# A change to a kernel

A Trainium2 kernel in raw Bass. Each change is traced through the code before it is run; then its result is given, and at the end why.

## The inputs

From the reference program:

~~~python
D_MODEL = 1024
BATCH = 1
SEQ = 256
DEPTH = 1
GRID_W = 64
CTX_LEN = 256
D_MIX = D_MODEL
D_FOURIER = D_MIX // 4
FOURIER_GROUPS = 4
D_FG = D_FOURIER // FOURIER_GROUPS
HEAD_DIM = 64
NA_HEADS = (D_MIX // 2) // HEAD_DIM
D_NA = NA_HEADS * HEAD_DIM
D_CONV = D_MIX - D_FOURIER - D_NA
CONV_WIDTH = 3
D_IN_PROJ = D_FOURIER + 3 * D_NA + 3 * D_CONV
NA_KH = 8
NA_KW = 16
NA_QB = 16
NA_KB = 32
N_GROUPS = 4
EXPERTS_PER_GROUP = 8
N_EXPERTS = N_GROUPS * EXPERTS_PER_GROUP
TOP_K = 2
D_EXPERT = 512
EPS = 1e-6
NEG_INF = -1e30
DEPTH_2 = 2
N_MIXERS = 4
D_FF = 2816
NORM_EPS = 1e-6
GN_EPS = 1e-5
ROPE_THETA = 10000.0
Q_BLOCK = 128
NEG_INF_2 = -1e30
A_HEADS = 16
A_HEAD_DIM = 64
A_PATTERNS = ((128, 1), (512, 4), (2048, 16))
A_GROUPS = len(A_PATTERNS)
A_WIDTH = A_GROUPS * A_HEADS * A_HEAD_DIM
B_HEADS = 16
B_NOPE = 64
B_ROPE = 32
B_QK = B_NOPE + B_ROPE
B_VDIM = 64
B_Q_RANK = 384
B_KV_RANK = 256
C_HEADS = 8
C_KDIM = 128
C_VDIM = 256
C_CHUNK = 128
D_WIDTH = 1024
LRU_C = 8.0
def setup_inputs(seed=0):
    out = dict(first_inputs(seed))
    for name, value in second_inputs(seed + 1).items():
        if name != "x":
            out[name + "_2"] = value
    return out
def setup_inputs(seed=0):
    import zlib
    import numpy as np
    out = dict(_drawn_inputs(seed))
    spreads = {}
    factors = {'rpb': 8.0,
     'b_rg': 8.0,
     'b_re': 5.021,
     'a_q_gain_2': 6.367,
     'a_k_gain_2': 6.363,
     'b_q_a_gain_2': 7.284,
     'b_kv_a_gain_2': 4.251,
     'b_q_gain_2': 8.0,
     'b_k_gain_2': 7.244}
    for name, (base, spread) in spreads.items():
        noise = np.random.default_rng([zlib.crc32(name.encode()), seed]).standard_normal(out[name].shape)
        drawn = base * np.exp(spread * noise) if base else spread * noise
        out[name] = __import__('jax').numpy.asarray(drawn.astype(out[name].dtype))
    for name, factor in factors.items():
        out[name] = (out[name] * factor).astype(out[name].dtype)
    return out
~~~

## The kernel

This version passes the check below. Parts that the changes do not touch are left out, as marked.

~~~python
import math
from contextlib import ExitStack
import numpy as np
import concourse.bass as bass
from concourse import mybir
ALU = mybir.AluOpType
ACT = mybir.ActivationFunctionType
AX = mybir.AxisListType
f32 = mybir.dt.float32
f32r = mybir.dt.float32r
i32 = mybir.dt.int32
D = 1024
KT = D // 128
T = 256
NT = T // 128
# ... lines 16 to 20 left out
GROUPS = 3
AD = 64
AW = GROUPS * 128
B_NOPE, B_ROPE, B_QK, B_V = 64, 32, 96, 64
B_QR, B_KVR = 384, 256
B_IN = B_QR + B_KVR + B_ROPE
SLOT = 3072
# ... lines 28 to 35 stand in the diff
FAR = -1e30
SR = 2048
R_SLOTS = 5
RING_SLOTS, N_EARLY = 16, 18
# ... lines 40 to 42 left out
PAIR_STEPS = EXPERTS // 2
ROUNDS = T // CAP
# ... lines 45 to 55 left out
    for _ in range(count):
# ... lines 57 to 60 left out
class Chain:
    def __init__(self, eng, sem, base=0):
        self.eng, self.sem, self.base, self.n = eng, sem, base, 0
    def add(self, ins):
        ins.then_inc(self.sem, 1)
        self.n += 1
    def wait(self):
        self.eng.wait_ge(self.sem, self.base + self.n)
# ... lines 69 to 71 left out
def norm_and_transpose(nc, M, n, kind, banks, late):
    X, SS, RS, GC, XH, XL = M.X, M.SS, M.RS, M.GC, M.XH, M.XL
    TRB = [M.PS[:, b, :] for b in banks]
    g0 = KT * n
    after_ffn = n in M.ffn_before
    between = not after_ffn or kind == "latent"
    a, p, v, e = nc.scalar, nc.gpsimd, nc.vector, nc.tensor
    rows = M.rows_before[n]
    def turn(n4):
        t, q, _ = halves(n4)
# ... lines 82 to 85 left out
        for k in range(4 * q, 4 * q + 4):
            m = e.transpose(TRB[k // 2][:, T * (k % 2) + 128 * t:T * (k % 2) + 128 * t + 128],
# ... lines 88 to 101 stand in the diff
        at_least(a, M.squared, NT * (n - 1) + t)
        a.activation(M.JUNK[:], X[:, t], ACT.Square, scale=D ** -0.5, accum_out=SS[:, t:t + 1]).then_inc(M.squared, 1)
# ... lines 104 to 136 left out
    def pool():
        for t in range(NT if n else 0):
            r = RS[:, t:t + 1]
            p.wait_ge(M.squared, NT * (n - 1) + t + 1)
            p.tensor_scalar(r, SS[:, t:t + 1], 1.0, EPS, ALU.mult, ALU.add).then_inc(M.rstd, 1)
            p.wait_ge(M.rstd, 4 * (n - 1) + 2 * t + 1)
            p.tensor_tensor(r, r, M.HF[:, 0:1], ALU.pow).then_inc(M.rstd, 1)
        for t in range(NT):
            if n:
                r = RS[:, t:t + 1]
                p.wait_ge(M.rstd, 4 * (n - 1) + 2 * t + 2)
# ... lines 148 to 150 left out
            if kind == "ffn":
                p.tensor_scalar(M.ROW_SCALE[:, t], M.ID[:], 0.0, r, ALU.mult, ALU.add).then_inc(M.rows_made, 1)
# ... lines 153 to 193 left out
def ffn(nc, M, n_norm, f, w_in, w_out, raw_free):
    XH, XL, X, PS, s = M.XH, M.XL, M.X, M.PS, M.ffn
# ... lines 196 to 202 left out
    a, v, e, sp = nc.scalar, nc.vector, nc.tensor, nc.sync
# ... lines 204 to 261 left out
        def hidden(j, i, first=False):
# ... lines 263 to 272 left out
        def chunk(j, i, first=False, further=True):
# ... lines 274 to 278 left out
        chunk(0, 0, first=True)
# ... lines 280 to 292 left out
    def add(n4):
        t, _, cols = halves(n4)
        v.wait_ge(s.y_done, 4 * f + n4 + 1)
        v.scalar_tensor_tensor(X[:, t, cols], Y[:, n4], 0.5, X[:, t, cols], ALU.mult, ALU.add).then_inc(M.x_ready, 1)
    M.add.append(add)
    M.y_done.append((s.y_done, 4 * f + 4))
    def pe():
        def turn_row():
            e.wait_ge(M.rows_made, M.rows_before[n_norm] + NT)
# ... lines 302 to 304 left out
        def gate_up(j, i, first=False, between=None):
# ... lines 306 to 322 left out
        def down(j, i, first=False, last=False):
            e.wait_ge(s.dn_lo[j], i + (u0 + 2))
            e.wait_ge(s.hh_done[j] if last else s.hl_done[j], i + (u0 + 1))
            for n4 in range(4):
                t, _, cols = halves(n4)
# ... lines 328 to 341 left out
        gate_up(0, 0, first=True)
        gate_up(1, 0, between=turn_row)
        down(0, 0, first=True)
# ... lines 345 to 351 left out
def dilated(nc, M, n_norm, w_in, w_out, raw_free):
    s, t_ = M.dil, M.att
    PS = M.PS
    FB = [PS[:, 0, :], PS[:, 1, :]]
# ... lines 356 to 364 stand in the diff
    SPLIT_ROWS = 6
    OTH, OTL = (M.RR[:, SPLIT_ROWS * T * n:SPLIT_ROWS * T * (n + 1)].rearrange("p (k t) -> p k t", k=SPLIT_ROWS) for n in range(2))
    EARLY, LATE = (0, 5), (5, KT)
    stat = lambda which, h, t: which[2 * t + h]
# ... lines 369 to 375 stand in the diff
        c = 3 * j + q
        return c % 2, i * 3 + c // 2
# ... lines 378 to 383 left out
    def high(i, j, q):
        slot, u = chunk(i, j, q)
        a.wait_ge(s.w_in[slot], u * 48 + 48)
        a.activation(M.HI[:, slot], M.RAW[:, slot], ACT.Copy).then_inc(s.w_hi[slot], 1)
# ... lines 388 to 392 left out
    def project(i, j, q, t, ks=range(KT), first=False, between=None):
        slot, u = chunk(i, j, q)
        if ks[0] == 0:
            if t == 0:
                e.wait_ge(s.w_lo[slot], u + 1)
            at_least(e, s.fb_free, i * 12 + (6 * j + 2 * q + t - 1))
        first = first and q == 0 and t == 0
        def each(k, low):
            for n, (x, w) in enumerate([(M.XL, M.HI)] if low else [(M.XH, M.HI), (M.XH, M.LO)]):
                yield (FB[t][:, 0:AW], x[:, k, 128 * t:128 * t + 128], part(w, slot)[:, k].rearrange("p g n -> p (g n)"),
                       k == 0 and n == 0 and not low, k == KT - 1 and low)
        if first:
            m = as_it_comes(e, M, n_norm, ks, each)
        for k in () if first else ks:
            for n, (x, w) in enumerate([(M.XL, M.HI), (M.XH, M.LO), (M.XH, M.HI)]):
                m = e.matmul(FB[t][:, 0:AW], x[:, k, 128 * t:128 * t + 128],
                             part(w, slot)[:, k].rearrange("p g n -> p (g n)"),
                             start=(k == 0 and n == 0), stop=(k == KT - 1 and n == 2))
            if between and k == 1:
                between()
        if ks[-1] == KT - 1:
# ... lines 414 to 423 stand in the diff
        at_least(v, s.nr, i * 28 + (14 * j + 7 * q))
        n.add(v.tensor_tensor(SQ[:], QK[:, q], QK[:, q], ALU.mult))
        n.wait()
        n.add(v.tensor_reduce(M.SSH[:, 12 * q:12 * q + 12], SQ[:].rearrange("p t (h d) -> p (t h) d", d=AD),
                              axis=AX.X, op=ALU.add))
# ... lines 429 to 453 left out
    def turn(i, j, q):
        e.wait_ge(s.nr, i * 28 + (14 * j + 7 * q + 7))
        for t in range(NT):
# ... lines 457 to 463 stand in the diff
    def turn_out(i, j, q):
        for t in range(NT):
            a.wait_ge(s.qt_full, i * 8 + (4 * j + 2 * q + t + 1))
            a.activation((QT, KTT)[q][:, j, :, 128 * t:128 * t + 128],
# ... lines 468 to 477 stand in the diff
        for g in range(GROUPS):
            for h in range(2):
# ... lines 480 to 498 stand in the diff
        for h in range(2):
            a.wait_ge(t_.sc_read, softmax_of(i, j, t, h) + 1)
            a.activation(SC[h][t], SC[h][t], ACT.Exp, bias=stat(M.NM, h, t), scale=-1.0,
                         accum_out=stat(M.SM, h, t)).then_inc(t_.exp_done, 1)
    def divided(i, j, t):
        for h in range(2):
            n = softmax_of(i, j, t, h)
            v.wait_ge(t_.exp_done, n + 1)
# ... lines 507 to 556 stand in the diff
        for r in range(3):
            k = 3 * slot + r
            sp.dma_start(M.RAW[:, slot, D * r:D * r + D], w_out[128 * k:128 * k + 128, :]).then_inc(s.w_in[slot], 16)
    def high_out(slot, lo=0, hi=3):
        at = slice(D * lo, D * hi)
        a.wait_ge(s.w_in[slot], 13 * 48)
        a.activation(M.HI[:, slot, at], M.RAW[:, slot, at], ACT.Copy).then_inc(s.w_hi[slot], 1)
    def low_out(slot, lo=0, hi=3):
        at = slice(D * lo, D * hi)
# ... lines 566 to 589 left out
    def act():
        def body(i, j, bi, bj, following, first=False):
# ... lines 592 to 604 left out
            if not first:
                turned_out(bi, bj, 1)
            project_out(i, j, 1, 1)
            if following:
# ... lines 609 to 616 stand in the diff
            turn_out(i, j, 0)
            turn_out(i, j, 1)
        body(0, 0, 0, 0, (0, 1), first=True)
# ... lines 620 to 625 left out
        project_out(LAST, 1, 2, 1)
        exponent(LAST, 1, 0)
        high_out(1, 0, 1)
        exponent(LAST, 1, 1)
# ... lines 630 to 637 stand in the diff
    def pool():
        for j in range(2):
# ... lines 640 to 646 left out
        def body(i, j, bi, bj, following, first=False):
# ... lines 648 to 668 left out
        body(0, 0, 0, 0, (0, 1), first=True)
# ... lines 670 to 683 left out
    def pe():
        def body(i, j, bi, bj, first=False):
            if not first:
                scores_first(bi, bj)
# ... lines 688 to 694 stand in the diff
            if not first:
                weighted(bi, bj, 0)
                turn_weights(bi, bj, 1)
# ... lines 698 to 707 stand in the diff
            project(i, j, 2, 1, ks=range(4, KT))
        def out(n, ks):
            q, t = divmod(n, 2)
            for k in ks:
                tokens = slice(128 * t, 128 * t + 128)
                if k < SPLIT_ROWS:
                    at = slice(D * (k % 3) + 512 * q, D * (k % 3) + 512 * q + 512)
                    for c, (o, w) in enumerate([(OTH, M.HI), (OTH, M.LO), (OTL, M.HI)]):
                        m = e.matmul(PS[:, n, :], o[:, k, tokens], w[:, k // 3, at], start=k == 0 and c == 0, stop=False)
                else:
                    m = e.matmul(PS[:, n, :], M.OT[:, k, tokens], M.R[:, D * k + 512 * q:D * k + 512 * q + 512],
                                 start=False, stop=k == KT - 1)
            return m
        body(0, 0, 0, 0, first=True)
# ... lines 722 to 725 left out
        i, j = LAST, 1
        scores_first(i, j)
        e.wait_ge(t_.o_free, OUTS + PAIRS - 1)
        e.wait_ge(s.fb_free, 6 * PAIRS)
# ... lines 730 to 738 stand in the diff
            out(n, range(6, 7))
        weighted(i, j, 0)
        turn_weights(i, j, 1)
# ... lines 742 to 751 stand in the diff
            out(n, range(6, 7))
        e.wait_ge(t_.o_free, OUTS + PAIRS)
# ... lines 754 to 758 left out
    def first_high(late):
# ... lines 760 to 762 left out
        a.activation(part(M.HI, 0)[:, lo:hi], part(M.RAW, 0)[:, lo:hi], ACT.Copy).then_inc(s.w_hi[0] if late else M.mix.xh, 1)
# ... lines 764 to 770 left out
def add_output(M, s, v, n4, y):
    t, _, cols = halves(n4)
    v.wait_ge(s.y_done, n4 + 1)
    v.tensor_tensor(M.X[:, t, cols], y, M.X[:, t, cols], ALU.add).then_inc(M.x_ready, 1)
def latent(nc, M, n_norm, w_in, w_q_up, w_kv_up, w_out, raw_free):
    s, t_ = M.lat, M.att
    PS = M.PS
    C, CT, PRE, SQ, SWAP, QR, QKT, V = M.b_C, M.b_CT, M.b_PRE, M.b_SQ, M.b_SWAP, M.b_QR, M.b_QKT, M.b_V
    KPE, KA, KB = M.b_KPE, M.b_KA, M.b_KB
    v, a, e, sp, p = nc.vector, nc.scalar, nc.tensor, nc.sync, nc.gpsimd
# ... lines 781 to 790 left out
    TB = [PS[:, b, :] for b in (4, 7)]
    SCORES = [[PS[:, 2 + h, 0:128], PS[:, 2 + h, 128:384]] for h in range(2)]
# ... lines 793 to 799 stand in the diff
    stat = lambda which, h, t: which[2 * h + t]
    def softmax_of(m, h, t):
        return SOFTMAXES + 4 * m + 2 * h + t
    turned = lambda m: KEYS_DONE + 6 * m + 3
# ... lines 804 to 808 left out
    def high(c):
        a.wait_ge(s.w_in[c], 48 * 13 + 16)
        a.activation(down_chunk(M.HI, c), down_chunk(M.RAW, c), ACT.Copy).then_inc(s.w_hi[c], 1)
# ... lines 812 to 855 left out
    def keys_out(m):
# ... lines 857 to 860 left out
        a.activation(PRE[:, :, 2:4, 0:B_NOPE], KVB[:, :, :, 0:B_NOPE], ACT.Copy).then_inc(s.squares, 1)
# ... lines 862 to 897 left out
    def scale(m):
# ... lines 899 to 930 left out
    def shifted(m):
        for h in range(2):
            if m:
                v.wait_ge(t_.pt_full, FILLS + 2 * (m - 1) + h + 1)
            for t in range(NT):
                v.wait_ge(t_.sc_full, softmax_of(m, h, 1) + 1)
                v.sem_inc(M.passed, 1)
                v.tensor_tensor_reduce(out=SC[h][t], in0=SCORES[h][t], in1=M.MASK[:, MASK_B[t]:MASK_B[t] + 128 * (t + 1)],
                                       scale=-(B_QK ** -0.5), scalar=3.0e38, op0=ALU.add, op1=ALU.min,
# ... lines 940 to 953 left out
    def turn_weights(m):
        for h in range(2):
            e.wait_ge(t_.p_ready, softmax_of(m, h, 1) + 1)
            if h == 1 and m < LAST:
                e.wait_ge(s.qt_done, 2 * (m + 1) + 2)
            if m:
                e.wait_ge(t_.pt_done, FILLS + 2 * (m - 1) + h + 1)
            for n, (t, col) in enumerate(((0, 0), (1, 0), (1, 128))):
                x = e.transpose(M.PTB[h][:, 128 * n:128 * n + 128], SC[h][t][:, col:col + 128], M.ID[:])
            x.then_inc(t_.pt_full, 1)
# ... lines 964 to 969 left out
    def weighted(m):
        e.wait_ge(t_.o_free, OUTS + m)
        e.wait_ge(t_.pt_done, FILLS + 2 * m + 2)
        for n, (t, kt) in enumerate(((0, 0), (1, 0), (1, 1))):
            for h in range(2):
                x = e.matmul(M.OB[64 * h:64 * h + 64, 128 * t:128 * t + 128], V[:, m % 4, kt, h],
                             PT[h][:, 128 * n:128 * n + 128], start=n < 2, stop=n != 1)
        x.then_inc(t_.pv_done, 1)
# ... lines 978 to 1010 left out
    def act():
# ... lines 1012 to 1020 left out
        for k in range(5):
            a.wait_ge(s.ct_full, min(2 * (k // 2) + 2, 5))
            a.activation(CT[:, k], CTB[k // 2][:, T * (k % 2):T * (k % 2) + T], ACT.Copy,
                         scale=M.GC[:, GC_BA + k:GC_BA + k + 1]).then_inc(s.ct_done, 1)
# ... lines 1025 to 1085 left out
    def pe():
# ... lines 1087 to 1117 left out
        def out(n, ks):
            q, t = divmod(n, 2)
            for k in ks:
                e.wait_ge(t_.o_free, OUTS + k + 1)
                tokens, cols = slice(128 * t, 128 * t + 128), slice(512 * q, 512 * q + 512)
                if k < SPLIT_ROWS:
                    e.wait_ge(s.w_lo[0], MIX_LOADS + 2 + k)
                    for c, (o, w) in enumerate([(M.XH, M.HI), (M.XH, M.LO), (M.XL, M.HI)]):
                        x = e.matmul(YB[n], o[:, k, tokens], row_of(w, k)[:, cols], start=k == 0 and c == 0, stop=False)
                else:
                    x = e.matmul(YB[n], M.OT[:, k, tokens], wo_at(k)[:, cols], start=False, stop=k == KT - 1)
            return x
# ... lines 1130 to 1146 left out
        e.wait_ge(s.nr, added(LAST))
        e.wait_ge(s.squares, 4 * LAST + 1)
# ... lines 1149 to 1154 left out
        e.wait_ge(s.squares, 4 * LAST + 4)
        out(1, range(0, 5))
        weighted(LAST - 1)
        e.wait_ge(s.qt_done, 2 * LAST + 2)
# ... lines 1159 to 1162 left out
        e.wait_ge(t_.sc_read, softmax_of(LAST, 0, 1) + 1)
# ... lines 1164 to 1175 left out
def rope_tables(nc, M):
# ... lines 1177 to 1181 left out
    ANG, TURNS, CS = M.r_ANG, M.r_TURNS, M.r_CS
    NF = 48
    def dve():
        n = Chain(v, s.ch)
        v.wait_ge(M.small_in, M.n_small)
# ... lines 1187 to 1193 stand in the diff
            n.add(v.tensor_scalar(tr, ANG[:], 1 / two_pi, quarter, ALU.mult, ALU.add))
            n.wait()
# ... lines 1196 to 1229 left out
def conditioning(nc, M, w_ada, b_ada):
    e, a, v, sp, s = nc.tensor, nc.scalar, nc.vector, nc.sync, M.ada
# ... lines 1232 to 1234 left out
        at = 9 * g + (m - 1) % 9 if g else n
        return at % R_SLOTS, at // R_SLOTS
    def load(n):
# ... lines 1238 to 1240 left out
        dst = M.R[:, SR * slot:SR * slot + SR]
        if m == 0:
            sp.dma_start(dst[0:1], b_ada[:, SR * g:SR * g + SR]).then_inc(s.r_in[slot], 16)
        else:
            sp.dma_start(dst, w_ada[128 * (m - 1):128 * m, SR * g:SR * g + SR]).then_inc(s.r_in[slot], 16)
# ... lines 1246 to 1272 left out
    def bias_row(g):
# ... lines 1274 to 1276 left out
        bias = M.R[0:1, SR * slot:SR * slot + SR]
# ... lines 1278 to 1304 left out
def first_mixer(nc, M, A, rope_act, rope_dve):
    e, a, v, sp, p, s = nc.tensor, nc.scalar, nc.vector, nc.sync, nc.gpsimd, M.mix
    PS = M.PS
    TRB = [PS[:, b, :] for b in (6, 7, 2, 3)]
    FB = [PS[:, 4, :], PS[:, 5, :]]
    load, product, weighted_rows, bias_row, partition_sums, rows_out, turn_rows, columns_out = conditioning(nc, M, A["w_ada"], A["b_ada"])
# ... lines 1311 to 1316 left out
    SIDES = [(lambda k: M.XH[:, k], lambda k: M.XL[:, k]), (lambda k: CXP(M.HI, k), lambda k: CXP(M.LO, k))]
# ... lines 1318 to 1322 left out
    USES = list(uses())
# ... lines 1324 to 1327 left out
    SCORES, OB = [PS[:, 2, :], PS[:, 3, :]], PS[:, 0, 0:T]
    SC = lambda n, h: M.SPLIT[:, (8192, 11264)[n % 2] + 512 * h:(8192, 11264)[n % 2] + 512 * h + 512]
    PT = lambda h: (M.m_PT, M.MR[:, 0])[h]
    stat = lambda which, n, h: which[2 * (n % 2) + h]
    t_ = M.att
# ... lines 1333 to 1382 left out
        for g0 in range(KT):
            p.dma_start(M.N2[16 * g0:16 * g0 + 16], A["gains"][:, GC_N2 + g0:GC_N2 + g0 + 1]
                        .rearrange("(p k) a -> p (k a)", k=KT), allow_slow_non_contiguous=True).then_inc(M.moe.rows_in, 16)
        for g, first, dst in ((1, 2, M.SH2), (2, 0, M.MSC[:, 2])):
# ... lines 1387 to 1439 left out
        def turned_out(n):
            for h in range(2):
                a.wait_ge(t_.pt_full, 2 * n + h + 1)
                at_least(a, t_.pv_done, 2 * n + h - 1)
                a.activation(PT(h), M.PTB[h], ACT.Copy).then_inc(t_.pt_done, 1)
# ... lines 1445 to 1557 left out
        for col in (0, T + 1):
# ... lines 1559 to 1646 left out
        def turn_weights(n):
            for h in range(2):
                e.wait_ge(t_.p_ready, 2 * n + h + 1)
                at_least(e, t_.pt_done, 2 * n + h - 1)
                for kt in range(4):
                    mm = e.transpose(M.PTB[h][:, 128 * kt:128 * kt + 128], SC(n, h)[:, 128 * kt:128 * kt + 128], M.ID[:])
                mm.then_inc(t_.pt_full, 1)
        def weighted(n):
            pr, t = divmod(n, 2)
            if n == 0:
                e.wait_ge(M.ada.mr, 12)
            if t == 0:
                at_least(e, t_.o_free, pr)
            e.wait_ge(t_.pt_done, 2 * n + 2)
            for kt in range(4):
                for h in range(2):
                    mm = e.matmul(OB[64 * h:64 * h + 64, 128 * t:128 * t + 128],
                                  M.V0[:, kt, 128 * pr + 64 * h:128 * pr + 64 * h + 64], PT(h)[:, 128 * kt:128 * kt + 128],
                                  start=kt == 0, stop=kt == 3)
                    if kt == 3:
                        mm.then_inc(t_.pv_done, 1)
# ... lines 1668 to 1783 left out
def experts(nc, M, A):
    e, a, v, sp, p, s = nc.tensor, nc.scalar, nc.vector, nc.sync, nc.gpsimd, M.moe
    PS, XN = M.PS, M.XN
    TRB = [PS[:, b, :] for b in (6, 7, 2, 3)]
# ... lines 1788 to 2116 left out
    sync2, act2, dve2, pe2, _ = passes(PAIR_STEPS, ROUNDS * PAIR_STEPS)
# ... lines 2118 to 2164 left out
    def dve():
# ... lines 2166 to 2177 left out
        by_tile = lambda ap: ap.rearrange("p (t n) -> p t n", t=NT)
# ... lines 2179 to 2202 left out
        step(v.tensor_reduce(M.GW, GE, axis=AX.X, op=ALU.add))
# ... lines 2204 to 2216 left out
        M.counts_from = 6 + n.n
# ... lines 2218 to 2251 left out
def program(nc, A, out):
    with ExitStack() as c:
        M = Names()
        def sb(name, shape, dtype=f32):
            return c.enter_context(nc.sbuf_tensor(name, shape, dtype))
# ... lines 2257 to 2262 left out
        M.X = sb("X", [128, NT, D])
        M.ID = sb("ID", [128, 128])
        M.GC = sb("GC", [128, N_GC])
        with nc.sbuf_tensor("XH_SLOT", [128, SR], f32) as M.XH_SLOT:
            pass
        M.XH = sb("XH", [128, KT, T], f32r)
        with nc.sbuf_tensor("SPARE", [128, 3072], f32) as M.SPARE:
            pass
        M.XL, M.HH, M.HL = sb("XL", [128, KT, T], f32r), sb("HH", [128, 2, T], f32r), sb("HL", [128, 2, T], f32r)
        M.RAW = sb("RAW", [128, 2, SLOT])
        with nc.sbuf_tensor("SPLIT", [128, 4 * SLOT], f32) as M.SPLIT:
            pass
        M.HI, M.LO = sb("HI", [128, 2, SLOT], f32r), sb("LO", [128, 2, SLOT], f32r)
# ... lines 2276 to 2279 left out
        M.R = sb("R", [128, 11776])
        M.MASK = sb("MASK", [128, N_MASK])
# ... lines 2282 to 2288 stand in the diff
        M.NM, M.SM, M.RC = ([stats[:, 4 * n + b:4 * n + b + 1] for b in range(4)] for n in range(3))
        M.FLAG = sb("FLAG", [1, 1], i32)
        ARENA = 12544
        arena = sb("ARENA", [128, ARENA])
        end = [0]
        def carve(*shape, at=None):
            n = math.prod(shape)
            start = end[0] if at is None else at
            end[0] = start + n
            assert end[0] <= ARENA
            ap = arena[:, start:start + n]
            if len(shape) == 2:
                return ap.rearrange("p (a b) -> p a b", a=shape[0])
            if len(shape) == 3:
                return ap.rearrange("p (a b c) -> p a b c", a=shape[0], b=shape[1])
            if len(shape) == 4:
                return ap.rearrange("p (a b c d) -> p a b c d", a=shape[0], b=shape[1], c=shape[2])
            return ap
        M.WF = carve(2, FH, at=11268)
        M.MC, M.CRAW = carve(96), carve(KT, 2)
        M.CS = M.SPARE[:, 2048:2048 + 32 * KT].rearrange("p (k n) -> p k n", k=KT)
        M.MSC, M.SH2, M.ONES = carve(3, KT), carve(KT), carve(128)
        M.N2 = carve(KT)
        M.WR, M.BR = carve(KT, N_GROUPS + EXPERTS), carve(N_GROUPS + EXPERTS)
        M.DFT = M.MASK[:, 0:1280]
        M.UPPER, M.IOTA, M.DESC = M.MASK[:, 1280:1408], M.MASK[:, 1408:1472], M.MASK[:, 1472:1504]
        M.MR = M.R[:, R_SLOTS * SR:R_SLOTS * SR + 1536].rearrange("p (g n) -> p g n", g=3)
        tm = carve(4, T, at=0)
        M.TM = [tm[:, k] for k in range(4)]
        M.JUNK1 = carve(D)
        M.r_ANG, M.r_TURNS, M.r_CS = carve(NT, 48), carve(2, NT, 48), carve(2, NT, 48)
        M.QT0, M.KT0, M.V0 = carve(4, T, at=0), carve(4, 2 * T), carve(4, 512)
        M.FT, M.BT, M.CT0, M.HT0 = carve(2, T), carve(2, T), carve(2, T), carve(2, T)
        M.XN, M.CX = carve(NT, D), carve(NT, D)
        M.mix_XN = M.XN
        M.mix_OT = carve(KT, T, at=7168)
        M.ACC = carve(SR, at=7168)
        M.FA, M.m_PT, M.CHP = carve(2, 512, at=9216), carve(512), carve(2, T + 2)
        M.FOT = carve(512, at=5120)
        M.G2B, M.G1B = carve(D, at=0), carve(D, at=6144)
        M.TMPX = [carve(512, at=2048), carve(512)]
        beside = [M.RAW[:, n // 2, SR + 512 * (n % 2):SR + 512 * (n % 2) + 512] for n in range(4)]
        M.BIAS = beside
        M.BIASZ = M.RAW[:, :, SR:].rearrange("p a (b n) -> p a b n", b=2)[:, :, :, T:]
        M.moe_XN = carve(NT, D, at=1024)
        M.XT2 = carve(KT, T)
        M.XNF = carve(NT, D, at=3072)
        M.XG, M.SGM, M.HM, M.HT, M.YS = carve(KT, 128), carve(512), carve(512), carve(512), carve(D)
        M.OH, M.SW = carve(2, NT, 128), carve(2)
        M.KEY, M.CW = carve(NT, KEYS), carve(NT, KEYS)
        M.SLOT14, M.SLOT18 = carve(SR), arena[:, 6656:6656 + SR]
        M.NFR, M.m_JUNK = M.R[:, 3 * SR:3 * SR + D], M.SLOT14[:, 0:D]
        M.CNT = carve(1)[0:1]
        M.LG = carve(NT * (N_GROUPS + EXPERTS), at=5120)
        M.GE, M.OHG, M.T4 = carve(8), carve(8), carve(8)
        M.EM, M.T32, M.OH1, M.OH2 = carve(64), carve(64), carve(64), carve(64)
        M.MX, M.PK, M.ED, M.GW, M.P1, M.P2 = carve(6), carve(2), carve(2), carve(2), carve(2), carve(2)
        M.WRS, M.BALL, M.BROW = carve(KT, N_GROUPS + EXPERTS, at=5632), carve(N_GROUPS + EXPERTS), carve(N_GROUPS + EXPERTS)
        M.SC2 = carve(KT)
        ot = carve(KT, T, at=0)
# ... lines 2349 to 2356 stand in the diff
        M.a_QK, M.a_SQ, M.a_QR = carve(2, NT, AW), carve(NT, AW), carve(2, NT, AW)
        M.a_QT, M.a_KT, M.a_V = carve(2, GROUPS, T), carve(2, GROUPS, T), carve(2, NT, AW)
        M.b_C, M.b_CT = carve(NT, B_IN, at=base), carve(5, T)
        M.b_PRE, M.b_SQ, M.b_QR = carve(NT, 4, B_QK), carve(NT, 4, B_QK), carve(NT, 4, B_QK)
        M.b_QKT, M.b_WO = carve(4, T)[0:B_QK], carve(D)
        M.b_V = arena[:, end[0]:end[0] + 4 * NT * 2 * B_V].rearrange("p (m t h d) -> p m t h d", m=4, t=NT, h=2)
        carve(4 * NT * 2 * B_V)
        after_b_V = end[0]
        M.GS, M.ROW_SCALE, M.ROW = carve(2, 2 * T, at=5120), carve(NT, 128), carve(T)
        M.SG, M.H = carve(2, T), carve(2, T)
        end[0] = after_b_V
        M.b_SWAP, M.b_KPE, M.b_KA, M.b_KB = carve(NT, 2, B_ROPE), carve(NT, B_ROPE), carve(NT, B_ROPE), carve(NT, B_ROPE)
        M.PS = c.enter_context(nc.psum_tensor("PS", [128, 8, 512], f32))
        M.TRB = M.PTB = [M.PS[:, 6, :], M.PS[:, 7, :]]
        M.OB = M.PS[:, 5, 0:T]
        (M.x_ready, M.squared, M.turned, M.xh_done, M.xl_done, M.rstd, M.rows_made, M.small_in) = \
            sems("", "x_ready squared turned xh_done xl_done rstd rows_made small_in")
        M.small2, M.ones_set, M.out_written = sems("", "small2 ones_set out_written")
        M.late_in = sem("late_in")
        M.att = Names()
        (M.att.sc_full, M.att.sc_read, M.att.exp_done, M.att.recip, M.att.p_ready, M.att.pt_full, M.att.pt_done, M.att.pv_done) = \
            sems("t_", "sc_full sc_read exp_done recip p_ready pt_full pt_done pv_done")
        M.att.o_free, = sems("t_", "o_free")
        M.ffn = Names()
        M.ffn.y_done, = sems("f_", "y_done")
        (M.ffn.gu_in, M.ffn.dn_in, M.ffn.gu_hi, M.ffn.gu_lo, M.ffn.dn_hi, M.ffn.dn_lo, M.ffn.gu_used, M.ffn.dn_used) = \
# ... lines 2383 to 2385 left out
        (M.dil.y_done, M.dil.wo_in, M.dil.fb_full, M.dil.fb_free, M.dil.nr, M.dil.rs, M.dil.qt_full, M.dil.qt_done) = \
            sems("a_", "y_done wo_in fb_full fb_free nr rs qt_full qt_done")
# ... lines 2388 to 2401 left out
        (M.mix.xl, M.mix.fb_full, M.mix.fb_free, M.mix.fo_full, M.mix.fo_done, M.mix.zeroed, M.mix.y_done, M.mix.xu) = \
            sems("m_", "xl fb_full fb_free fo_full fo_done zeroed y_done xu")
# ... lines 2404 to 2412 left out
        M.moe.fin, M.moe.keys, M.moe.rows_in = sems("e_", "fin keys rows_in")
# ... lines 2414 to 2416 left out
        (M.steps.cm_done, M.steps.yh_done, M.steps.yl_done, M.steps.y_done, M.steps.sc_full, M.steps.acc) = \
            sems("s_", "cm_done yh_done yl_done y_done sc_full acc")
# ... lines 2419 to 2470 left out
        def _(sp):
            mixer[0]()
            moe[0]()
            for n, (sync, *_) in enumerate(phases):
# ... lines 2475 to 2481 stand in the diff
                sp.dma_start(out[128 * t:128 * t + 128, cols], M.X[:, t, cols]).then_inc(M.out_written, 16)
            sp.wait_ge(M.out_written, 64)
        @block.scalar
        def _(a):
            a.dma_start(M.X[:], A["x"].rearrange("(t p) n -> p t n", p=128)).then_inc(M.mix.x_in, 16)
# ... lines 2487 to 2492 left out
        def _(p):
# ... lines 2494 to 2504 left out
        def _(v):
# ... lines 2506 to 2512 left out
            for n, (_, _, _, _, _, norm, dve, _, _) in enumerate(phases):
                norm()
                if n == 1:
                    v.wait_ge(M.small2, 80)
# ... lines 2517 to 2520 left out
        def _(e):
# ... lines 2522 to 2529 left out
def kernel(**inputs):
    import concourse.bacc as bacc
    from concourse.bass_utils import run_bass_kernel_spmd
    given = {name: np.asarray(value) for name, value in inputs.items()}
    def columns(vector):
        return vector.reshape(-1, 128).T
    def on_all(row):
        return np.broadcast_to(row, (128, row.shape[-1]))
    def two(name):
        return given[name].reshape(given[name].shape[1:])
    zero_or_far = lambda ok: np.where(ok, 0.0, FAR).astype(np.float32)
    q, k = np.arange(T)[:, None], np.arange(T)[None, :]
# ... lines 2542 to 2548 stand in the diff
    angle256 = 2 * np.pi * ((n256[:, None] * n256[None, :]) % T) / T
    both = lambda m: np.kron(np.eye(2), m)
    tiles = lambda m: m.reshape(NT, 128, T).transpose(1, 0, 2).reshape(128, NT * T)
# ... lines 2552 to 2555 left out
    row, col = n256 // 64, n256 % 64
    start = np.clip(col - 8, 0, 64 - 16)[:, None]
    inside = (col[None, :] >= start) & (col[None, :] < start + 16)
    bias = two("rpb")[:, row[None, :] - row[:, None] + 7, np.clip(col[None, :] - col[:, None] + 15, 0, 30)]
    bias = np.where(inside[None], bias, np.float32(FAR))
    A = dict(
        x=given["x"][0], ctx=given["ctx"][0],
        conditions=np.stack([given["c"][0], given["c_ctx"]], axis=-1).reshape(KT, 128, 2).transpose(1, 0, 2),
        w_ada=two("w_ada"), b_ada=given["b_ada"], w_in=two("w_in"), w_fourier=two("w_fourier"), w_out=two("w_out"),
# ... lines 2565 to 2571 stand in the diff
        identity=np.eye(128, dtype=np.float32), constants=constants.astype(np.float32), mask=mask,
        ffn_w_in=given["ffn_w_in_2"], ffn_w_out=given["ffn_w_out_2"], a_w_in=two("a_w_in_2"), a_w_out=two("a_w_out_2"),
# ... lines 2574 to 2583 left out
~~~

## The check

Each version is built for the chip and then run in the instruction-level simulator with its race detector on. The run must end, and the outputs must be finite and agree with the reference within bounds. A version can fail by a data race, a semaphore race, a deadlock, NaN or inf, wrong values, a read of memory that it has not written, or a refusal by the build. The simulator fills memory that was never written with NaN and refuses most reads of bytes that still belong to an earlier tile.

## Change 1, to the kernel above

~~~diff
--- before.py
+++ after.py
@@ -28,8 +28,8 @@
 MIX_LOADS = 5
 N_USES = 14
 LOADS = 12
-MASK_A = [0, 384]
-MASK_B = [1152, 1280]
+MASK_A = [0, 512]
+MASK_B = [1024, 1152]
 N_MASK = 1536
 GC_N1, GC_N2, GC_BA, GC_CONV = 48, 56, 64, 69
 N_GC = 75
@@ -88,14 +88,19 @@
                             X[:, t, 128 * k:128 * k + 128], M.ID[:])
             if t and k % 2:
                 m.then_inc(M.turned, 1)
+    def by_tile(ap):
+        return ap.rearrange("p (e r) -> p e r", e=NT)
+    def tokens(k):
+        at = TRB[k // 2][:, T * (k % 2):T * (k % 2) + T]
+        return at.rearrange("p (r e) -> p e r", e=NT) if kind == "dilated" else by_tile(at)
     def high(k):
         a.wait_ge(M.turned, 4 * n + k // 2 + 1)
-        a.activation(XH[:, k], TRB[k // 2][:, T * (k % 2):T * (k % 2) + T], ACT.Copy,
+        a.activation(by_tile(XH[:, k]), tokens(k), ACT.Copy,
                      scale=GC[:, g0 + k:g0 + k + 1]).then_inc(M.xh_done, 1)
     def low(k):
         v.wait_ge(M.xh_done, KT * n + 2 * (k // 2) + 2)
-        v.scalar_tensor_tensor(XL[:, k], TRB[k // 2][:, T * (k % 2):T * (k % 2) + T],
-                               GC[:, g0 + k:g0 + k + 1], XH[:, k].bitcast(f32),
+        v.scalar_tensor_tensor(by_tile(XL[:, k]), tokens(k),
+                               GC[:, g0 + k:g0 + k + 1], by_tile(XH[:, k].bitcast(f32)),
                                ALU.mult, ALU.subtract).then_inc(M.xl_done, 1)
     def square(t):
         a.wait_ge(M.x_ready, 4 * n + t + 3)
@@ -356,9 +361,9 @@
     QK, SQ, QR, QT, KTT, V = M.a_QK, M.a_SQ, M.a_QR, M.a_QT, M.a_KT, M.a_V
     w_in_v = w_in.rearrange("(k p) (q g n) -> p k q g n", p=128, q=3, g=GROUPS)
     v, a, e, sp, p = nc.vector, nc.scalar, nc.tensor, nc.sync, nc.gpsimd
-    WIDTH = [GROUPS * 128, GROUPS * T]
-    WIDE = PS[:, 2:5, :].rearrange("p a b -> p (a b)")
-    SCORES = [[PS[:, 2, 0:AW], WIDE[:, 0:2 * AW]], [PS[:, 4, 0:AW], WIDE[:, 2 * AW:4 * AW]]]
+    WIDTH = 512
+    SCORES = [[PS[:, 2, :], PS[:, 4, :]], [PS[:, 3, :], PS[:, 2, :]]]
+    OWN = M.RSB[:, 0:NT]
     SC, PT = M.a_SC, M.a_PT
     SOFTMAXES, FILLS, OUTS = 16, 16, 4
     LAST = PAIRS // 2 - 1
@@ -369,7 +374,7 @@
     def softmax_of(i, j, t, h):
         return i * 8 + (SOFTMAXES + 4 * j + 2 * t + h)
     def fill_of(i, j, f, h):
-        return i * 12 + (FILLS + 6 * j + 2 * f + h)
+        return i * 8 + (FILLS + 4 * j + 2 * f + h)
     def part(buf, slot):
         return buf[:, slot].rearrange("p (k g n) -> p k g n", k=KT, g=GROUPS)
     def chunk(i, j, q):
@@ -414,10 +419,19 @@
             m.then_inc(s.fb_full, 1)
     def project_out(i, j, q, t):
         a.wait_ge(s.fb_full, i * 12 + (6 * j + 2 * q + t + 1))
-        if first_pair(i, j) and q == 0:
-            a.wait_ge(M.rstd, 4 * (n_norm - 1) + 2 * t + 2)
+        if first_pair(i, j) and (q, t) == (0, 0):
+            a.wait_ge(M.mix.fo_full, 5)
+            a.activation(OWN, PS[:, 3, 0:NT], ACT.Copy).then_inc(M.mix.xl, 1)
+            a.wait_ge(M.mix.xl, 17)
         dst = QK[:, q, t] if q < 2 else V[:, j, t]
-        a.activation(dst, FB[t][:, 0:AW], ACT.Copy, scale=M.RS[:, t:t + 1]).then_inc(s.fb_free, 1)
+        a.activation(dst, FB[t][:, 0:AW], ACT.Copy, scale=OWN[:, t:t + 1]).then_inc(s.fb_free, 1)
+    def turn_rows():
+        e.wait_ge(M.rstd, 4 * n_norm)
+        for parity in range(NT):
+            for t in range(NT):
+                m = e.matmul(PS[64 * t:64 * t + 64, 3, parity:parity + 1], M.ID[:].rearrange("p (r e) -> p e r", e=NT)[:, parity],
+                             M.RS[:, t:t + 1], start=True, stop=True)
+        m.then_inc(M.mix.fo_full, 1)
     def square_sums(i, j, q):
         n = Chain(v, s.nr, i * 28 + (14 * j + 7 * q))
         v.wait_ge(s.fb_free, i * 12 + (6 * j + 2 * q + 2))
@@ -457,7 +471,7 @@
             if q:
                 e.wait_ge(s.qt_done, i * 8 + (4 * j + t + 1))
             elif not first_pair(i, j):
-                e.wait_ge(t_.pt_done, i * 12 + (FILLS + 6 * j))
+                e.wait_ge(t_.pt_done, fill_of(i, j, 0, 0))
             for g in range(GROUPS):
                 m = e.transpose(M.PTB[t][:, 128 * g:128 * g + 128], QR[:, q, t, 128 * g:128 * g + 128], M.ID[:])
             m.then_inc(s.qt_full, 1)
@@ -468,10 +482,13 @@
                          M.PTB[t][:, 0:AW].rearrange("p (g n) -> p g n", g=GROUPS), ACT.Copy).then_inc(s.qt_done, 1)
     def first_pair(i, j):
         return isinstance(i, int) and i == 0 and j == 0
+    def keys(t, g):
+        return slice(0, T) if g == 0 else slice(128 * t, 128 * t + 128)
+    def columns(g):
+        return slice(0, T) if g == 0 else slice(128 * g + 128, 128 * g + 256)
     def score(i, j, t, h, g):
-        w = 128 * (t + 1)
-        return e.matmul(SCORES[h][t][:, g * w:(g + 1) * w], QT[64 * h:64 * h + 64, j, g, 128 * t:128 * t + 128],
-                        KTT[64 * h:64 * h + 64, j, g, 0:w], start=True, stop=True)
+        return e.matmul(SCORES[h][t][:, columns(g)], QT[64 * h:64 * h + 64, j, g, 128 * t:128 * t + 128],
+                        KTT[64 * h:64 * h + 64, j, g, keys(t, g)], start=True, stop=True)
     def scores_first(i, j):
         e.wait_ge(s.qt_done, i * 8 + (4 * j + 4))
         e.wait_ge(t_.sc_read, softmax_of(i, j, 0, 0))
@@ -480,19 +497,19 @@
                 m = score(i, j, 0, h, g)
                 if g == GROUPS - 1:
                     m.then_inc(t_.sc_full, 1)
+        for g in range(GROUPS):
+            m = score(i, j, 1, 0, g)
+        m.then_inc(t_.sc_full, 1)
     def scores_second(i, j):
-        e.wait_ge(t_.sc_read, softmax_of(i, j, 1, 0))
-        for h, g in ((0, 0), (1, 1), (0, 1), (1, 2)):
-            score(i, j, 1, h, g)
-        score(i, j, 1, 0, 2).then_inc(t_.sc_full, 1)
-    def scores_rest(i, j):
-        e.wait_ge(t_.sc_full, softmax_of(i, j, 1, 0) + 1)
-        score(i, j, 1, 1, 0).then_inc(t_.sc_full, 1)
+        e.wait_ge(t_.sc_read, softmax_of(i, j, 0, 0) + 1)
+        for g in range(GROUPS):
+            m = score(i, j, 1, 1, g)
+        m.then_inc(t_.sc_full, 1)
     def shifted(i, j, t):
         for h in range(2):
-            v.wait_ge(t_.sc_full, softmax_of(i, j, t, h if t == 0 else 1) + 1)
+            v.wait_ge(t_.sc_full, softmax_of(i, j, t, h) + 1)
             v.sem_inc(M.passed, 1)
-            v.tensor_tensor_reduce(out=SC[h][t], in0=SCORES[h][t], in1=M.MASK[:, MASK_A[t]:MASK_A[t] + WIDTH[t]],
+            v.tensor_tensor_reduce(out=SC[h][t], in0=SCORES[h][t], in1=M.MASK[:, MASK_A[t]:MASK_A[t] + WIDTH],
                                    scale=-(AD ** -0.5), scalar=3.0e38, op0=ALU.add, op1=ALU.min,
                                    accum_out=stat(M.NM, h, t)).then_inc(t_.sc_read, 1)
     def exponent(i, j, t):
@@ -507,50 +524,53 @@
             v.reciprocal(stat(M.RC, h, t), stat(M.SM, h, t)).then_inc(t_.recip, 1)
             v.wait_ge(t_.recip, n + 1)
             v.tensor_scalar(SC[h][t], SC[h][t], stat(M.RC, h, t), None, ALU.mult).then_inc(t_.p_ready, 1)
-    def blocks(f):
-        return [(128 * g, 0, g) for g in range(GROUPS)] if f == 0 else [(T * g + 128 * (f - 1), f - 1, g) for g in range(GROUPS)]
-    def turn_weights(i, j, f):
-        t = min(f, 1)
-        if f == 0:
+    def blocks(t):
+        return [(0, 0), (1, 0), (t, 1), (t, 2)]
+    def turn_weights(i, j, t):
+        if t == 0:
             e.wait_ge(s.qt_done, i * 8 + (4 * j + 4))
         for h in range(2):
             e.wait_ge(t_.p_ready, softmax_of(i, j, t, h) + 1)
-            if f:
-                e.wait_ge(t_.pt_done, fill_of(i, j, f - 1, h) + 1)
-            for at, (col, _, _) in enumerate(blocks(f)):
-                m = e.transpose(M.PTB[h][:, 128 * at:128 * at + 128], SC[h][t][:, col:col + 128], M.ID[:])
+            if t:
+                e.wait_ge(t_.pt_done, fill_of(i, j, 0, h) + 1)
+            for at in range(4):
+                m = e.transpose(M.PTB[h][:, 128 * at:128 * at + 128], SC[h][t][:, 128 * at:128 * at + 128], M.ID[:])
             m.then_inc(t_.pt_full, 1)
-    def turned_out(i, j, f):
+    def turned_out(i, j, t):
         for h in range(2):
-            a.wait_ge(t_.pt_full, fill_of(i, j, f, h) + 1)
-            if f == 2 or not first_pair(i, j):
-                a.wait_ge(t_.pv_done, fill_of(i, j, (-1, -2, 0)[f], h) + 1)
-            a.activation(PT[f % 2][h], M.PTB[h][:, 0:AW], ACT.Copy).then_inc(t_.pt_done, 1)
-    def weighted(i, j, f):
-        t = min(f, 1)
-        if f == 0:
+            a.wait_ge(t_.pt_full, fill_of(i, j, t, h) + 1)
+            if not first_pair(i, j):
+                a.wait_ge(t_.pv_done, fill_of(i, j, t - 2, h) + 1)
+            a.activation(PT[t][h], M.PTB[h], ACT.Copy).then_inc(t_.pt_done, 1)
+    def weighted(i, j, t):
+        if t == 0:
             e.wait_ge(t_.o_free, i * 2 + (OUTS + j))
-        e.wait_ge(t_.pt_done, fill_of(i, j, f, 1) + 1)
-        for at, (_, kt, g) in enumerate(blocks(f)):
+        e.wait_ge(t_.pt_done, fill_of(i, j, t, 1) + 1)
+        for at, (kt, g) in enumerate(blocks(t)):
             for h in range(2):
                 m = e.matmul(M.OB[64 * h:64 * h + 64, 128 * t:128 * t + 128],
-                             V[:, j, kt, 128 * g + 64 * h:128 * g + 64 * h + 64], PT[f % 2][h][:, 128 * at:128 * at + 128],
-                             start=at == 0 and f < 2, stop=at == GROUPS - 1 and f != 1)
-                if at == GROUPS - 1:
+                             V[:, j, kt, 128 * g + 64 * h:128 * g + 64 * h + 64], PT[t][h][:, 128 * at:128 * at + 128],
+                             start=at == 0, stop=at == 3)
+                if at == 3:
                     m.then_inc(t_.pv_done, 1)
     def whole(i):
         return isinstance(i, int) and i == LAST
+    def in_order(ap):
+        return ap.rearrange("p (r e) -> p e r", e=NT)
+    BY_TILE = M.OB.rearrange("p (e r) -> p e r", e=NT)
     def output(i, j):
-        a.wait_ge(t_.pv_done, fill_of(i, j, 2, 1) + 1)
+        a.wait_ge(t_.pv_done, fill_of(i, j, 1, 1) + 1)
         if whole(i):
-            a.activation(M.OT[:, 2 * i + j], M.OB, ACT.Copy).then_inc(t_.o_free, 1)
+            a.activation(in_order(M.OT[:, 2 * i + j]), BY_TILE, ACT.Copy).then_inc(t_.o_free, 1)
         else:
-            a.activation(OTH[:, bass.ds(i * 2 + j, 1)].rearrange("p a n -> p (a n)"), M.OB, ACT.Copy).then_inc(M.mix.fo_done, 1)
+            a.activation(in_order(OTH[:, bass.ds(i * 2 + j, 1)].rearrange("p a n -> p (a n)")), BY_TILE, ACT.Copy
+                         ).then_inc(M.mix.fo_done, 1)
     def output_low(i, j):
         if not whole(i):
             pair = bass.ds(i * 2 + j, 1)
             v.wait_ge(M.mix.fo_done, i * 2 + (j + 5))
-            v.tensor_tensor(OTL[:, pair].rearrange("p a n -> p (a n)"), M.OB, OTH[:, pair].rearrange("p a n -> p (a n)").bitcast(f32),
+            v.tensor_tensor(in_order(OTL[:, pair].rearrange("p a n -> p (a n)")), BY_TILE,
+                            in_order(OTH[:, pair].rearrange("p a n -> p (a n)").bitcast(f32)),
                             ALU.subtract).then_inc(t_.o_free, 1)
     def load_out(slot):
         at_least(sp, s.w_lo[slot], 12)
@@ -609,8 +629,6 @@
                 high(*following, 0)
             else:
                 high_out(0)
-            if not first:
-                turned_out(bi, bj, 2)
             project_out(i, j, 2, 0)
             if not first:
                 output(bi, bj)
@@ -630,8 +648,7 @@
         turned_out(LAST, 1, 0)
         for r in range(1, 3):
             high_out(1, r, r + 1)
-        for f in range(1, 3):
-            turned_out(LAST, 1, f)
+        turned_out(LAST, 1, 1)
         output(LAST, 1)
         a.wait_ge(s.qt_full, 4 * PAIRS + 1)
         M.after(n_norm).first_high()
@@ -688,7 +705,7 @@
             project(i, j, 0, 0, first=first)
             if not first:
                 scores_second(bi, bj)
-            project(i, j, 0, 1, between=None if first else lambda: scores_rest(bi, bj))
+            project(i, j, 0, 1, between=turn_rows if first else None)
             if not first:
                 turn_weights(bi, bj, 0)
             project(i, j, 1, 0)
@@ -698,10 +715,7 @@
             project(i, j, 1, 1)
             if not first:
                 weighted(bi, bj, 1)
-                turn_weights(bi, bj, 2)
             project(i, j, 2, 0)
-            if not first:
-                weighted(bi, bj, 2)
             turn(i, j, 0)
             project(i, j, 2, 1, ks=range(0, 4))
             turn(i, j, 1)
@@ -730,9 +744,7 @@
         e.wait_ge(s.w_lo[0], 13)
         out(0, range(0, 3))
         scores_second(i, j)
-        out(1, range(0, 1))
-        scores_rest(i, j)
-        out(1, range(1, 3))
+        out(1, range(0, 3))
         turn_weights(i, j, 0)
         e.wait_ge(s.wo_in, 32)
         for n in range(2):
@@ -742,10 +754,8 @@
         out(2, range(0, 3))
         out(3, range(0, 3)).then_inc(s.qt_full, 1)
         weighted(i, j, 1)
-        turn_weights(i, j, 2)
         e.wait_ge(s.w_lo[1], 15)
         out(0, range(3, 6))
-        weighted(i, j, 2)
         for n in range(1, 4):
             out(n, range(3, 6))
         for n in range(2, 4):
@@ -793,7 +803,7 @@
     SC = [[M.b_SC[:, 384 * h:384 * h + 128], M.b_SC[:, 384 * h + 128:384 * h + 384]] for h in range(2)]
     PT = [M.b_PT[:, 384 * h:384 * h + 384] for h in range(2)]
     YB = [PS[:, b, :] for b in (0, 1, 4, 2)]
-    SOFTMAXES, FILLS, SUMS, OUTS, KEYS_DONE = 48, 64, 64, 12, 7
+    SOFTMAXES, FILLS, SUMS, OUTS, KEYS_DONE = 48, 48, 64, 12, 7
     LAST = PAIRS - 1
     EARLY, LATE = (0, 3), (3, KH)
     SPLIT_ROWS, OT_HIGHS = 6, 10
@@ -1187,7 +1197,8 @@
         n.add(v.tensor_copy(M.POSF[:], M.POS[:]))
         n.wait()
         for t in range(NT):
-            n.add(v.tensor_scalar(ANG[:, t], M.FREQ[:], M.POSF[:, t:t + 1], None, ALU.mult))
+            n.add(v.tensor_scalar(ANG[:, t, 0:32], M.FREQ[:, 0:32], M.POSF[:, NT + t:NT + t + 1], None, ALU.mult))
+            n.add(v.tensor_scalar(ANG[:, t, 32:NF], M.FREQ[:, 32:NF], M.POSF[:, t:t + 1], None, ALU.mult))
         n.wait()
         for which, quarter in enumerate((0.0, 0.25)):
             tr, cs = TURNS[:, which], CS[:, which]
@@ -2282,7 +2293,7 @@
         M.ROPE_A, M.ROPE_B = sb("ROPE_A", [128, NT, 2, 2, AD]), sb("ROPE_B", [128, NT, 2, B_QK + B_ROPE])
         M.SS, M.RS, M.HF = sb("SS", [128, NT]), sb("RS", [128, NT]), sb("HF", [128, 24])
         M.HG, M.FREQ = sb("HG", [128, 320]), sb("FREQ", [128, 48])
-        M.POS, M.POSF = sb("POS", [128, NT], i32), sb("POSF", [128, NT])
+        M.POS, M.POSF = sb("POS", [128, 2 * NT], i32), sb("POSF", [128, 2 * NT])
         M.SSH, M.RSH, M.SSB, M.RSB = sb("SSH", [128, 24]), sb("RSH", [128, 24]), sb("SSB", [128, 4]), sb("RSB", [128, 4])
         M.SS4, M.RS4 = M.SSB, M.RSB
         stats = sb("STATS", [128, 12])
@@ -2349,8 +2360,8 @@
         base = end[0]
         junk = carve(D)
         beyond = lambda at, n: M.R[:, KT * D + at:KT * D + at + n]
-        M.a_SC = [[carve(384, at=base), carve(768)], [beyond(0, 384), beyond(384, 768)]]
-        M.a_PT = [[carve(384), carve(384)], [beyond(1152, 384), beyond(1536, 384)]]
+        M.a_SC = [[carve(512, at=base), carve(512)], [beyond(0, 512), beyond(512, 512)]]
+        M.a_PT = [[carve(512), beyond(1024, 512)], [beyond(1536, 512), beyond(2048, 512)]]
         M.b_SC, M.b_PT = carve(768, at=base), carve(768)
         base = base + 384 + 768 + 384 + 384
         end[0] = base
@@ -2475,7 +2486,7 @@
                 sync()
                 if n == 0:
                     sp.wait_ge(M.x_ready, 4)
-                    sp.dma_start(M.MASK[:], A["mask"]).then_inc(M.small2, 16)
+                    sp.dma_start(M.MASK[:, 0:1408], A["mask"]).then_inc(M.small2, 16)
             for n4 in range(4):
                 t, _, cols = halves(n4)
                 sp.wait_ge(M.x_ready, 24 + n4 + 1)
@@ -2542,7 +2553,8 @@
     gap = q - k
     bands = [zero_or_far((gap >= 0) & (gap % dilation == 0) & (gap <= window)) for window, dilation in ((128, 1), (512, 4), (2048, 16))]
     causal = zero_or_far(gap >= 0)
-    mask = np.concatenate([b[:128, :128] for b in bands] + [b[128:] for b in bands] + [causal[:128, :128], causal[128:]], axis=1)
+    masks = [np.concatenate([bands[0][t::2, 0::2], bands[0][t::2, 1::2]] + [b[t::2, t::2] for b in bands[1:]], axis=1) for t in range(NT)]
+    mask = np.concatenate(masks + [causal[:128, :128], causal[128:]], axis=1)
     freq = np.concatenate([10000.0 ** (-np.arange(32) * 2.0 / 64), 10000.0 ** (-np.arange(16) * 2.0 / 32)])
     n64, n256 = np.arange(64), np.arange(T)
     angle64 = 2 * np.pi * ((n64[:, None] * n64[None, :]) % 64) / 64
@@ -2565,7 +2577,7 @@
         w_router=np.concatenate([two("w_rg"), two("w_re")], axis=1),
         b_router=np.concatenate([given["b_rg"], given["b_re"]], axis=1),
         w_gate=two("w_gate"), w_up=two("w_up"), w_down=two("w_down"), norm_final=on_all(given["norm_final"][None]),
-        bias=bias, positions=given["positions_2"].reshape(NT, 128).T, freq=on_all(freq.astype(np.float32)[None]),
+        bias=bias, positions=np.concatenate([given["positions_2"].reshape(NT, 128).T, given["positions_2"].reshape(128, NT)], axis=1), freq=on_all(freq.astype(np.float32)[None]),
         head_gains=on_all(np.concatenate([given[n][0] for n in ("a_q_gain_2", "b_q_gain_2", "a_k_gain_2", "b_k_gain_2")])[None]),
         gains=np.concatenate([columns(given[n]) for n in ("norm_gains_2", "norm1", "norm2", "b_q_a_gain_2", "b_kv_a_gain_2",
                                                           "w_conv")], axis=1),
~~~

### Trace

1. Hunks in order.
- Constants: MASK_A [0, 512], MASK_B [1024, 1152].
- Norm `high`/`low`: XH/XL columns are permuted for "dilated" through `tokens(k)`.
- Dilated setup: WIDTH 512, SCORES on PSUM banks 2, 3 and 4, OWN on RSB[:, 0:2].
- `fill_of`: 8 per i, 4 per pair.
- `project_out`: scale from OWN; waits `fo_full` 5 and `mix.xl` 17. New PE `turn_rows` on bank 3.
- `turn`: the `pt_done` wait is restated.
- `keys`/`columns`/`score`/`scores_first`/`scores_second`; `scores_rest` is removed.
- `blocks`/`turn_weights`/`turned_out`/`weighted`: two fills instead of three. Outputs go through strided views.
- `act()` and `pe()` bodies drop fill 2.
- Latent bases: `SOFTMAXES, FILLS, SUMS, OUTS, KEYS_DONE = 48, 48, 64, 12, 7`.
- Rope angles use two position sets; POS/POSF become 4 wide.
- a_SC/a_PT are resized; the mask load is 1408 columns; the host mask and positions change.

2. Does the mask fit its offsets? Each parity has 2 × 128 columns for group 0 plus two 128 blocks, so 512, and two parities give 1024. The causal parts add 128 + 256 = 1408. MASK_B[1] + 256 = 1408, which matches `M.MASK[:, 0:1408]`. Dilations 4 and 16 are even, so a query of parity t needs keys of parity t only, as `b[t::2, t::2]` has it. Closed.

3. Token order. `"p (r e) -> p e r"` puts token 2r+e at XH column 128e+r. `high`, `low` and the subtracted XH operand all use the same tile view. Q, K and V rows of tile t therefore hold tokens 2p+t. Positions column NT+t comes from `reshape(128, NT)`, which is token 2p+t; the first 32 frequencies use it and the other 16 use the old columns. POSF is copied whole before the read. Consistent.

4. Is OWN the right row scale? Lhs column r of `ID...[:, parity]` selects row 2r+parity, so PS[64t+r, 3, parity] = RS[2r+parity, t], token 128t+2r+parity = 2(64t+r)+parity. That is right. The wait is `M.rstd, 4 * n_norm`; the last norm increment is 4(n-1)+4 = 4n. A later start=True clears bits but no data, as the Trainium skill's PSUM page states, so column 0 survives column 1.

5. Could bank 3 still hold norm transposes when `turn_rows` writes it? `turn_rows` runs inside project(0,0,0,1), after project(0,0,0,0, first=True) has consumed XH and XL for every k through `as_it_comes`, whose body is left out. XL is produced by the last read of TRB. ACT reads bank 3 after `fo_full` 5. The first score write there waits for `qt_done`, which follows the projection copies on ACT. The base values 4 and 16 of `fo_full` and `mix.xl` are in unseen lines; `fo_done` has base 4 by `i * 2 + (j + 5)`.

6. Scores. `sc_full` order is t0h0, t0h1, t1h0, then t1h1, equal to 2t+h. Banks are 2, 3, 4, then 2 again. The reuse of bank 2 waits `sc_read, softmax_of(i, j, 0, 0) + 1`, the read of t0h0. For the next pair `scores_first` waits until all four earlier reads are done. Group 0 takes 0:256, group 1 256:384, group 2 384:512, all in one bank. The removed `scores_rest` took only its own wait with it.

7. Fills inside the dilated phase. Pair 0: fills 16 to 19. Pair 1: 20 to 23. The last, i=3, j=1: 24 + 16 + 4 = 44 to 47. `turned_out` at t=0 waits `pv_done` ≥ fill_of(-2, h)+1, the previous pair's t=0 use of the same PT buffer. `output` waits fill_of(1,1)+1, the last product of the pair. V tiles and weight blocks agree: (0,0), (1,0), (t,1), (t,2). No stall arises here.

8. Space. The arena part is 512 + 512 + 512 = 1536, below the 1920 that `base` skips. `beyond(2048, 512)` ends at R column 8192 + 2560 = 10752 of 11776. Inside the tensors; not all other users of that R range are printed.

9. What values do the shared `t_` semaphores have when the latent phase begins? The first mixer leaves 16 (FILLS = 16 in the dilated phase serves pt_full, pt_done and pv_done alike). Dilated pairs: KT = 8 with i up to 3 and two j, so 8.
- Softmax semaphores: 16 + 8·4 = 48, matching SOFTMAXES.
- pt_full and pt_done: formerly 16 + 8·6 = 64, now 16 + 8·4 = 48, matching the new FILLS.
- o_free: 4 + 8 = 12, matching OUTS.
- pv_done: `if at == 3: m.then_inc(t_.pv_done, 1)` runs for both h, two per call, two calls per pair. Formerly 16 + 48 = 64, now 48.

10. Which latent base serves `pv_done`? In the latent `weighted`, `x.then_inc(t_.pv_done, 1)` fires once per m, so its waits need a base. SOFTMAXES and FILLS are printed on the softmax and pt semaphores, and OUTS on o_free. SUMS = 64 equals the old pv_done total exactly and names the weighted sums. The lines that use SUMS are left out, so this assignment is inferred from the counts. The diff leaves SUMS at 64 while the real total is 48.

11. Consequence under that reading. The latent output for m = 0 waits for 65. After `weighted(0)` pv_done is 49. `weighted(1)` waits `t_.o_free, OUTS + 1` = 13, which cannot be reached before that output. Even without that wait, eight latent products reach 56. PE also sits in `out` on `o_free, OUTS + k + 1`. No other printed increment of pv_done can supply the missing 16. The output engine and PE wait on each other.

12. Remaining places. The final `out` sequence in the dilated phase keeps its weight waits. OT rows are restored to token order by `in_order`, and the low part subtracts matching views. Nothing found there.

13. Weighing. The dilated arithmetic and ordering trace clean. The one surviving fault is the stale SUMS = 64 against a pv_done total of 48, met on every schedule in the latent phase, before any output is written. The forecast is a hang; the doubt left is that SUMS's use is not printed.

Verdict before the run: it deadlocks (chance of passing: 14 in 100).

### Result

The version deadlocked.

~~~text
DeadlockException: Deadlock detected!
simulate(): machine quiescent with 23 timeline(s) still parked — deadlock:
  core 0 I-12218: parked on SemWait { wait: SyncWait { sync_type: semaphore, id: 118, ant_name: Some("t_pt_done"), wait_mode: sem_ge_imm, wait_value: Some(52), wait_reg: None }, receive_overhead_ns: 29 }
  core 0 I-1764: parked on SemWait { wait: SyncWait { sync_type: semaphore, id: 164, ant_name: Some("b_fb_full"), wait_mode: sem_ge_imm, wait_value: Some(16), wait_reg: None }, receive_overhead_ns: 0 }
  core 0 I-3242: parked on SemWait { wait: SyncWait { sync_type: semaphore, id: 119, ant_name: Some("t_pv_done"), wait_mode: sem_ge_imm, wait_value: Some(65), wait_reg: None }, receive_overhead_ns: 8 }
[cut]
~~~

## Trying a fix

Steps 9 to 11 found this fault. I-3242 waits for `t_pv_done` 65, likely stale `SUMS` 64 plus 1; eight pairs now leave 48. I-1764 holds the `b_fb_full` wait and I-12218 the `t_pt_done` wait, 52 = 48 + 2·1 + 2. `SUMS` has to be 48.

~~~diff
--- before.py
+++ after.py
@@ -804,5 +804,5 @@
     PT = [M.b_PT[:, 384 * h:384 * h + 384] for h in range(2)]
     YB = [PS[:, b, :] for b in (0, 1, 4, 2)]
-    SOFTMAXES, FILLS, SUMS, OUTS, KEYS_DONE = 48, 48, 64, 12, 7
+    SOFTMAXES, FILLS, SUMS, OUTS, KEYS_DONE = 48, 48, 48, 12, 7
     LAST = PAIRS - 1
     EARLY, LATE = (0, 3), (3, KH)
~~~

With `SUMS` at 48 the first latent output would wait for 49, which `weighted(0)` supplies, and each later product adds one. The new risk is that the lines using `SUMS` are not printed, and that the hang hid a later fault, such as a wrong value or another user of the R columns up to 10752. The dilated phase was traced without a fault, and the messages show the run reaching the latent phase, so a pass is likely. Chance of passing: 86 in 100.

The patched version passed the check.

The pass confirms that base 48 ends the hang; the patched version was not run on a chip. It cures the fault, adds no order and gives up nothing. The lines using `SUMS` were guessed at in the try. Its "52 = 48 + 2·1 + 2" is one of two printed fits: the h = 1 wait of `turn_weights(2)` also comes to 52. No other printed base needs mending.

## Why change 1 failed

The rule: a wait for at least a count ends only if the increments that can run without it bring the semaphore to that count. So a base carried into a later phase has to match the total that the earlier phases left: too high a base can leave the wait stuck, and too low a base can let it pass early. Before the change the third `weighted` call per pair supplied the missing 16. By the code's counts a chip would hang too (not run), and the Trainium skill's page on hangs lists unsatisfiable semaphore waits as a usual cause.

The trace in hindsight. The forecast was right. Step 9 decided it, recounting `pv_done` as 48, and step 10 tied the untouched 64 to that semaphore. Steps 10 and 11 guessed at the use of `SUMS`, whose lines are left out. The wait for 65 and the pass of the patched version bear out that it is the base for `pv_done`, but not that the line that waits is the latent output, as step 11 has it.

Step 11 is not borne out in "PE also sits in `out`": PE is one in-order stream, and the printed calls of `out` follow `s.squares, 4 * LAST + 4` or come close before it, with `LAST` 7, while the stuck `t_pt_done` wait fits only `weighted(1)` or `turn_weights(2)` among the printed lines. If it is `weighted(1)`, its wait for `o_free` 13 had already been met. Which lines wait on each other is not shown by the message.

To carry over. When a change alters how often a semaphore shared between phases is raised, recount its total at each phase boundary and check every later base constant, one semaphore at a time: here `pt_done` and `pv_done` both fell to 48 but used separate constants.
